# A change to a kernel

A Trainium2 kernel in raw Bass. Each change is traced through the code before it is run; then its result is given, and at the end why.

## The inputs

From the reference program:

~~~python
D_MODEL = 1024
BATCH = 1
SEQ = 512
DEPTH = 2
DEC_BATCH = 8
DEC_SEQ = 8
PAST_LEN = 512
PAGE_SIZE = 128
N_HEADS = 16
HEAD_DIM = D_MODEL // N_HEADS
N_A_LAYERS = DEPTH // 2
N_B_LAYERS = DEPTH - N_A_LAYERS
CONV_A_WIDTH = 31
FFN_CONV_WIDTH = 3
D_FF = ((8 * D_MODEL // 3 + 255) // 256) * 256
Q_BLOCK = 128
EPS = 1e-6
SB_BIAS_INIT = -7.0
kernel_name = 'yoco_conformer_stickbreak_decoder_step'
_drawn_inputs = setup_inputs
def setup_inputs(seed: int = 0) -> dict:
    key = jax.random.key(seed)
    ks = iter(jax.random.split(key, 40))
    def nrm(shape, scale):
        return jax.random.normal(next(ks), shape, jnp.float32) * scale
    def gain(shape):
        return 1.0 + nrm(shape, 0.05)
    n_pages = PAST_LEN // PAGE_SIZE
    n_used = DEC_BATCH * n_pages
    n_phys = n_used + n_used // 4
    page_table = jax.random.permutation(next(ks), n_phys)[:n_used].reshape(DEC_BATCH, n_pages).astype(jnp.int32)
    hd = N_HEADS * HEAD_DIM
    return {
        'x_prompt': nrm((BATCH, SEQ, D_MODEL), 1.0),
        'x_sample': nrm((DEC_BATCH, DEC_SEQ, D_MODEL), 1.0),
        'c_prompt': nrm((BATCH, D_MODEL), 1.0),
        'c_sample': nrm((DEC_BATCH, D_MODEL), 1.0),
        'state_conv_a': nrm((N_A_LAYERS, DEC_BATCH, CONV_A_WIDTH - 1, D_MODEL), 0.5),
        'state_ffn_conv': nrm((DEPTH, DEC_BATCH, FFN_CONV_WIDTH - 1, D_FF), 1.0),
        'cache_k': nrm((n_phys, PAGE_SIZE, N_HEADS, HEAD_DIM), 1.0),
        'cache_v': nrm((n_phys, PAGE_SIZE, N_HEADS, HEAD_DIM), 1.0),
        'page_table': page_table,
        'w_ada': nrm((DEPTH, D_MODEL, 6 * D_MODEL), D_MODEL ** -0.5),
        'b_ada': nrm((DEPTH, 6 * D_MODEL), 0.02),
        'g_pre_mix': gain((DEPTH, D_MODEL)),
        'g_post_mix': gain((DEPTH, D_MODEL)),
        'g_pre_ffn': gain((DEPTH, D_MODEL)),
        'g_post_ffn': gain((DEPTH, D_MODEL)),
        'w_a_in': nrm((N_A_LAYERS, D_MODEL, 2 * D_MODEL), D_MODEL ** -0.5),
        'w_a_dw': nrm((N_A_LAYERS, CONV_A_WIDTH, D_MODEL), CONV_A_WIDTH ** -0.5),
        'b_a_dw': nrm((N_A_LAYERS, D_MODEL), 0.02),
        'ln_a_g': gain((N_A_LAYERS, D_MODEL)),
        'ln_a_b': nrm((N_A_LAYERS, D_MODEL), 0.02),
        'w_a_out': nrm((N_A_LAYERS, D_MODEL, D_MODEL), D_MODEL ** -0.5),
        'g_kv': gain((D_MODEL,)),
        'w_kv': nrm((D_MODEL, 2 * hd), D_MODEL ** -0.5),
        'w_q': nrm((N_B_LAYERS, D_MODEL, hd), 0.5 * D_MODEL ** -0.5),
        'w_o': nrm((N_B_LAYERS, hd, D_MODEL), hd ** -0.5),
        'b_sb': SB_BIAS_INIT + nrm((N_B_LAYERS, N_HEADS), 0.1),
        'w_ffn_up': nrm((DEPTH, D_MODEL, 2 * D_FF), D_MODEL ** -0.5),
        'w_ffn_dw': nrm((DEPTH, FFN_CONV_WIDTH, D_FF), FFN_CONV_WIDTH ** -0.5),
        'b_ffn_dw': nrm((DEPTH, D_FF), 0.02),
        'w_ffn_down': nrm((DEPTH, D_FF, D_MODEL), D_FF ** -0.5),
    }
def setup_inputs(seed=0):
    import zlib
    import numpy as np
    out = dict(_drawn_inputs(seed))
    spreads = {}
    factors = {'ln_a_b': 3.499, 'b_ffn_dw': 5.696}
    for name, (base, spread) in spreads.items():
        noise = np.random.default_rng([zlib.crc32(name.encode()), seed]).standard_normal(out[name].shape)
        drawn = base * np.exp(spread * noise) if base else spread * noise
        out[name] = __import__('jax').numpy.asarray(drawn.astype(out[name].dtype))
    for name, factor in factors.items():
        out[name] = (out[name] * factor).astype(out[name].dtype)
    return out
~~~

## The kernel

This version passes the check below. Parts that the changes do not touch are left out, as marked.

~~~python
from collections import namedtuple
from contextlib import ExitStack
import numpy as np
import concourse.bass as bass
from concourse import mybir
F32 = mybir.dt.float32
F32R = mybir.dt.float32r
BF16 = mybir.dt.bfloat16
I32 = mybir.dt.int32
ALU = mybir.AluOpType
ACT = mybir.ActivationFunctionType
P = 128
D = 1024
C = D // P
TP = 512
NS, TS = 8, 8
TT = TP + NS * TS
HALF = TT // 2
HP = TP - HALF
NB = 1 + NS
DEPTH = 2
FF = 2816
FC = FF // P
FH = FC // 2
HEADS, HD = 16, 64
PAIRS = HEADS // 2
WA = 31
WF = 3
PAGE = 128
PAGES = 4
N_PHYS = 40
MODS = 6 * C
# ... lines 33 to 35 left out
LN_EXP = "natural_log_exp_and_others"
# ... lines 37 to 44 left out
ADA_TILES = 4
GROUP = ADA_TILES * 4
GROUPS = DEPTH * MODS // GROUP
PIECES = 2 * C
ADA_RING = 4
HN = 3
# ... lines 51 to 57 stand in the diff
    out = [Block("a_in", 0, u, None, 0, C, u, u) for u in range(2 * C)]
    def halves(phase, row, order):
        for h in range(2):
# ... lines 61 to 89 left out
    load, first, slot, prior = [], [], [], []
    held, used = [None] * RING, [-RING + n for n in range(RING)]
    at = {}
# ... lines 93 to 109 left out
def _banks():
# ... lines 111 to 113 left out
    for bl in BLOCKS:
# ... lines 115 to 135 left out
                holder[k] = ("single", k, singles[k])
            bank.append(k)
            drained.append(singles[k])
# ... lines 139 to 145 stand in the diff
NORM_STEPS += [(4, n, 0) for n in range(C)] + [(4, None, 1)] + [(4, n, 1) for n in range(C)]
NORM_STEPS += [(5, n, 0) for n in range(C)] + [(5, None, 1)] + [(5, n, 1) for n in range(C)]
STEP = {key: o for o, key in enumerate(NORM_STEPS)}
NORM_OF = {"a_in": 0, "a_out": 1, "k": 3, "q": 4}
# ... lines 150 to 156 left out
CHAINS = [_chain(0, 0, 2, "a_out", 0, True), _chain(0, 1, 2, "a_out", 0, False),
# ... lines 158 to 175 left out
        for out, at in ((made, k), (rounded, k - 1), (low, k - 2)):
# ... lines 177 to 187 left out
def half_cols(h):
    return h * HALF, (h + 1) * HALF
def prompt_cols(h):
    return h * HALF, min((h + 1) * HALF, TP)
def trunk_kernel(nc, x_in, c_in, par_in, b_sb_in, w_ada, w_k8, w_down, state_a, state_f,
                 cache_kt, cache_v, page_table, y_out, conv_a_p, conv_a_s, ffn_tails, k_out, v_out):
    with ExitStack() as ctx:
        cursor = [16512]
        def place(name, shape, dtype=F32, at=None):
            size = int(np.prod(shape[1:])) * (2 if dtype == BF16 else 4)
            size = (size + 31) // 32 * 32
            here = cursor[0] if at is None else at[0]
            if at is None:
                cursor[0] += size
            else:
                at[0] += size
                assert at[0] <= at[1], (name, at)
            return nc.alloc_sbuf_tensor_at(name, shape, dtype, offset=here)
# ... lines 206 to 209 left out
        def sem(name):
            return ctx.enter_context(nc.semaphore(name))
        x = place("x", [P, C, TT])
        raw_off = cursor[0]
        raw = [place(f"raw{s}", [P, FH * P]) for s in range(RING)]
# ... lines 215 to 220 stand in the diff
        bsb = place("bsb", [P, HEADS])
        bsb_sel = place("bsb_sel", [P, HEADS])
        bsb_row = place("bsb_row", [P, 1])
        one_row = place("one_row", [1, 64])
        mod = place("mod", [P, DEPTH, MODS, NB])
        a_mod = [place(f"a_mod{j}", [P, C, NB]) for j in range(2)]
        g_mod = [place(f"g_mod{j}", [P, C, NB]) for j in range(2)]
        mean_w = place("mean_w", [P, P])
# ... lines 229 to 233 left out
        eps_col = place("eps_col", [P, 1])
        rs = place("rs", [P, TT])
# ... lines 236 to 242 left out
        q_t = place("q_t", [P, PAIRS, TT], at=[y_off, y_off + C * TT * 4])
        wide = region(2 * FC * HALF * 4)
        act_hi = place("act_hi", [P, FC, HALF], F32R, at := wide())
        act_lo = place("act_lo", [P, FC, HALF], F32R, at)
        u_p = place("u_p", [P, C, WA - 1 + TP], at=(at := wide()))
# ... lines 248 to 253 stand in the diff
        att_new = place("att_new", [P, PAIRS, NS * TS], at=at)
        sp_hi = place("sp_hi", [P, KEY_COLS], F32R, at=at)
        z_seq = place("z_seq", [P, TP], at=at)
# ... lines 257 to 260 left out
        temp = region(229368 // 32 * 32 - cursor[0])
        at = temp()
        y_sq = [place(f"y_sq{j}", [P, HALF], at=at) for j in range(2)]
        y_sum = [place(f"y_sum{h}", [P, HALF], at=at) for h in range(2)]
        x_sq = place("x_sq", [P, 2, HALF], at=at)
        x_sum = place("x_sum", [P, 2, HALF], at=at)
        hn = [place(f"hn{j}", [P, HALF], at=at) for j in range(HN)]
# ... lines 268 to 279 stand in the diff
        val = place("val", [P, HALF], at=at)
        ge = place("ge", [P, HALF], at=at)
        prod = place("prod", [P, HALF], at=at)
        tails = place("tails", [P, FC, (1 + NS) * 2], at=at)
        f_state = place("f_state", [P, FC, NS * 2], at=at)
        at = temp()
# ... lines 286 to 298 left out
        ps = ctx.enter_context(nc.psum_tensor("ps", [P, 8, 512], F32))
        def slot(s):
            return ps[:, 2 * s:2 * s + 2, 0:HALF]
        def two(ap):
            return ap.rearrange("p (b t) -> p b t", b=2)
        STAT = 2
        def prm(name, index, count=1):
            return par[:, PAR[name] + index:PAR[name] + index + count]
        def seq(ap):
            return ap.rearrange("p (s t) -> p s t", s=NS)
        def seq_all(tile):
            return tile[:, :, TP:TT].rearrange("p c (s t) -> p c s t", s=NS)
        def by_seq(ap):
            return ap.unsqueeze(3).to_broadcast([P, C, NS, TS])
        s_x, s_c, s_par, s_bsb, s_pages, s_state = (
            sem(n) for n in ("x_in", "c_in", "par_in", "bsb_in", "pages_in", "conv_state_in"))
        s_fstate = sem("ffn_state_in")
        s_const = sem("constants")
        w_in = [sem(f"w_in{s}") for s in range(RING)]
        s_hi, s_lo, gemm_done = sem("w_hi_made"), sem("w_lo_made"), sem("block_multiplied")
# ... lines 319 to 324 stand in the diff
        diag_made, taps_pe = sem("tap_diagonals_made"), sem("pe_taps_added")
        sq_ready, sq_used, a_stat, a_rs = (sem(n) for n in ("sq_ready", "sq_summed", "ln_sum_done", "ln_scales"))
        a_ln = sem("ln_logarithm")
        ysq_ready, y_acc = sem("y_squared"), sem("y_sq_added")
        stat_done, ln_done, rs_ready = sem("stat_done"), sem("stat_logarithm"), sem("rs_ready")
        y_seq_scaled, y_normed, x_ready = sem("y_seq_scaled"), sem("y_normed"), sem("x_ready")
        xsq_ready, x_acc = sem("x_squared"), sem("x_sq_added")
        hn_made, hn_seq, silu_made, h_hi_ready, h_ready = (
            sem(n) for n in ("hn_made", "hn_seq_step", "silu_made", "h_hi_ready", "h_ready"))
        taps, conv_seq, conv_centred, pads_ready = (
            sem(n) for n in ("taps_added", "seq_taps_added", "conv_centred", "pads_zeroed"))
        cv_tap, conv_done, gelu_done = sem("cv_tap"), sem("conv_done"), sem("gelu_done")
        edge_put, tail_saved = sem("gate_edge_put"), sem("tail_saved")
# ... lines 338 to 356 left out
        def page_load(eng, i, t, buffer, cache, arrived):
            page = eng.value_load(pages[0:1, bass.ds(PAGES * i + t, 1)], min_val=0, max_val=N_PHYS - 1)
            eng.dma_start(buffer[t][:], cache[bass.ds(page, 1)].rearrange("a p c -> (a p) c")).then_inc(arrived[t], 16)
# ... lines 360 to 368 left out
        def wait_drained(eng, b):
            eng.wait_ge(bank_free[BANK[b]], DRAINED[b])
        @block.sync
# ... lines 372 to 380 stand in the diff
                src = w_down if bl.phase == "down" else w_k8
                if n >= RING:
                    sp.wait_ge(s_lo, n - RING + 1)
                sp.dma_start(raw[n % RING][:, 0:bl.k * P], src[bl.row]).then_inc(w_in[n % RING], 16)
            for n in range(PIECES):
                ada_piece(n)
            for n in range(RING):
# ... lines 388 to 397 stand in the diff
                weights(n)
            sp.wait_ge(s_pages, 16)
            sp.wait_ge(s_lo, O_LOAD + 1)
            sp.wait_ge(buffers_free, 1)
            for t in range(PAGES):
                page_load(sp, 0, t, k_page, cache_kt, k_in)
            for i in range(1, NS):
                sp.wait_ge(k_used, i)
                for t in range(PAGES):
                    page_load(sp, i, t, k_page, cache_kt, k_in)
            sp.wait_ge(k_used, NS)
            for n in range(O_LOAD + 2, LOADS):
                weights(n)
            for c in (N_CHAINS - 2, N_CHAINS - 1):
                lo, hi = half_cols(CHAINS[c].half)
# ... lines 413 to 417 left out
        def _(pe):
# ... lines 419 to 422 left out
            def norm_wait(norm, kb, h):
                pe.wait_ge(h_ready, STEP[norm, kb, h] + 1)
            def both_halves(b, ready=None):
                bl, s = BLOCKS[b], SLOT[LOAD[b]]
                pe.wait_ge(s_lo, LOAD[b] + 1)
                bank_wait(b)
                for kb in range(bl.k):
                    if ready is not None:
                        ready(kb)
                    for n, (w, v) in enumerate(((w_hi, h_hi), (w_hi, h_lo), (w_lo, h_hi))):
                        for h in range(2):
                            mm = pe.matmul(ps[:, 2 * BANK[b] + h, 0:HALF], lhsT=w[s][:, kb * P:(kb + 1) * P],
                                           rhs=v[:, kb, h * HALF:(h + 1) * HALF],
                                           start=(kb == 0 and n == 0), stop=(kb == C - 1 and n == 2))
                mm.then_inc(gemm_done, 1)
            def one_half(b, ready=None, kbs=None):
                bl, s = BLOCKS[b], SLOT[LOAD[b]]
                lo, hi = half_cols(bl.half)
# ... lines 441 to 446 left out
                for kb in kbs:
# ... lines 448 to 450 left out
                    for n in range(3):
                        w = (w_hi, w_hi, w_lo)[n]
                        v = ((act_hi, act_lo, act_hi) if down else (h_hi, h_lo, h_hi))[n]
                        mm = pe.matmul(ps[:, BANK[b], 0:HALF], lhsT=w[s][:, kb * P:(kb + 1) * P],
                                       rhs=v[:, at, :] if down else v[:, at, lo:hi],
                                       start=(at == 0 and n == 0), stop=(at == (FC if down else C) - 1 and n == 2))
                if bl.k - 1 in kbs:
                    mm.then_inc(gemm_done, 1)
            def stat_matmuls(src, start, stop):
                for b in range(2):
# ... lines 461 to 470 stand in the diff
                    if b - ch.ended == min(ch.y_stat, len(BLOCKS) - 1 - ch.ended):
                        pe.wait_ge(y_acc, (C - 1) * (c + 1))
                        pe.matmul(bank, lhsT=mean_w[:], rhs=y_sum[ch.half][:], start=True, stop=True)\
                            .then_inc(stat_done, 1)
                    if b - ch.ended == ch.x_stat and ch.norm is not None:
                        pe.wait_ge(x_acc, (C // 2) * (c + 1))
                        pe.matmul(bank, lhsT=mean_w[:], rhs=x_sum[:, 0, :], start=True, stop=True)\
# ... lines 478 to 487 stand in the diff
                pe.wait_ge(mod_copied, g + 1)
                if g:
                    pe.wait_ge(mod_ready, g)
                for q in range(4):
                    mm = pe.matmul(ps[:, 7, q * ADA_TILES * NB:(q + 1) * ADA_TILES * NB], lhsT=mod_t[:, q * P:(q + 1) * P],
                                   rhs=four_diag[:].rearrange("p a b -> p (a b)"), start=(q == 0), stop=True,
                                   skip_group_check=True)
                mm.then_inc(mod_turned, 1)
            def conv_taps(i):
                pe.wait_ge(pair_free[1], i + 1)
                pe.wait_ge(diag_made, PE_TAPS * (i + 1))
                if i >= 2:
                    pe.wait_ge(taps, TAP_STEPS * (i - 1))
                for k in range(PE_TAPS):
                    mm = pe.matmul(ps[:, 4 + i % 2, :], lhsT=diag[i % 2][:, k, :], rhs=u_p[:, i, k:k + TP],
# ... lines 503 to 542 stand in the diff
                if bl.phase in ("a_out", "k", "q") and (bl.pos == 0 or (bl.phase == "a_out" and bl.pos == 1)):
                    ready = lambda kb: norm_wait(NORM_OF[bl.phase], kb, bl.half)
                elif bl.phase == "up" and bl.pos == 0:
                    ready = lambda kb: norm_wait(5 if bl.layer else 2, kb, bl.half)
                elif bl.phase == "down" and bl.pos == 0:
                    ready = lambda kb: pe.wait_ge(act_ready, (2 * bl.layer + bl.half) * FC + bl.part * FH + kb + 1)
# ... lines 549 to 557 left out
            for n in range(C):
                b = V0 + n
                pe.wait_ge(s_lo, LOAD[b] + 1)
                for j in range(2):
                    kb = 2 * (n % 4) + j
                    if n < 4:
                        norm_wait(3, kb, 1)
                    for t in range(5):
# ... lines 566 to 569 left out
                        for q, (a, w) in enumerate(((h_hi, w_hi), (h_lo, w_hi), (h_hi, w_lo))):
                            mm = pe.matmul(ps[0:m, v_bank(n // 4, t), :], lhsT=a[:, kb, t * P:t * P + m],
# ... lines 572 to 749 left out
        def _(act):
            act.dma_start(c_raw[:], c_in).then_inc(s_c, 16)
            act.dma_start(par[:], par_in).then_inc(s_par, 16)
            act.wait_ge(s_c, 16)
            act.wait_ge(pads_ready, 1)
            act.activation(c_act[:, :, 0:NB], c_raw[:], ACT.Silu).then_inc(c_ready, 1)
            def split(n):
# ... lines 757 to 759 left out
                    act.wait_ge(gemm_done, PRIOR[n] + 1)
                act.activation(w_hi[SLOT[n]][:, 0:cols], raw[s][:, 0:cols], ACT.Copy).then_inc(s_hi, 1)
# ... lines 762 to 783 stand in the diff
                    act.activation(h_hi[:, :, TP:TT], hn_s[:], ACT.Copy).then_inc(h_hi_ready, 1)
                    return
                lo, hi = half_cols(h) if norm == 3 else prompt_cols(h)
                if norm == 3:
                    act.activation(h_hi[:, n, lo:hi], hn[o % HN][:, 0:hi - lo], ACT.Copy).then_inc(h_hi_ready, 1)
                else:
                    layer, at = SHIFT[norm]
                    act.activation(h_hi[:, n, lo:hi], hn[o % HN][:, 0:hi - lo], ACT.Identity,
                                   bias=mod[:, layer, at + n, 0:1]).then_inc(h_hi_ready, 1)
            def silu_step(n, h):
                o = STEP[1, n, h]
                act.wait_ge(hn_made, o + 1)
                act.activation(hn[o % HN][:], hn[o % HN][:], ACT.Silu, bias=prm("ln_a_b", n), scale=prm("ln_a_g", n))\
                    .then_inc(silu_made, 1)
            def silu_hi(n, h):
                o = STEP[1, n, h]
                act.wait_ge(silu_made, h * C + n + 1)
# ... lines 801 to 810 stand in the diff
                act.wait_ge(ada_done, PIECES * (g + 1))
                if g > 0:
# ... lines 813 to 822 stand in the diff
                    act.wait_ge(pair_free[1], i)
                act.activation(two(sig[:]), slot(0), ACT.Sigmoid).then_inc(pair_free[0], 1)
                split_ahead(2 * i)
                if i >= 2:
                    act.wait_ge(taps_pe, i - 1)
# ... lines 828 to 850 stand in the diff
                lo, hi = half_cols(h)
                act.preload_act_table_set(LN_EXP)
                act.wait_ge(stat_done, e + 1)
                act.activation(rs[:, lo:hi], ps[:, 2 * STAT + h, 0:HALF], ACT.Ln, bias=eps_col[:, 0:1]).then_inc(ln_done, 1)
                act.wait_ge(ln_done, e + 1)
                act.activation(rs[:, lo:hi], rs[:, lo:hi], ACT.Exp, scale=-0.5).then_inc(rs_ready, 1)
            def square_pair(c, p):
                lo, hi = half_cols(CHAINS[c].half)
# ... lines 859 to 861 left out
                act.activation((x_sq if p else x_sum)[:], x[:, 2 * p:2 * p + 2, lo:hi], ACT.Square).then_inc(xsq_ready, 1)
# ... lines 863 to 969 left out
            def weights(j, i):
                act.wait_ge(suffixed, 2 * i + (j + 1))
                act.activation(att[j][:], z_cols(j), ACT.Exp, bias=bsb[:, 2 * i + j:2 * i + j + 1]).then_inc(att_done, 1)
# ... lines 973 to 1035 left out
        def _(dve):
# ... lines 1037 to 1052 left out
            def bias_mod(g):
# ... lines 1054 to 1057 left out
                src = ps[:, 7, 0:GROUP * NB].rearrange("p (q t b) -> p t q b", q=4, b=NB)
                dve.wait_ge(mod_turned, g + 1)
                dve.tensor_tensor(out, src, b, ALU.add).then_inc(mod_ready, 1)
            COEF = {0: (0, 1), 2: (1, 3), 4: (0, 5), 5: (1, 7)}
            def norm_make(norm, n, h):
                o = STEP[norm, n, h]
                if norm in COEF:
                    a, count = a_mod[COEF[norm][0]], COEF[norm][1]
                    dve.wait_ge(coef_ready, count)
# ... lines 1067 to 1078 stand in the diff
                out = hn[o % HN][:, 0:hi - lo]
# ... lines 1080 to 1085 stand in the diff
                    dve.scalar_tensor_tensor(out=out, in0=x[:, n, lo:hi], scalar=scalar, in1=rs[:, lo:hi],
                                             op0=ALU.mult, op1=ALU.mult).then_inc(hn_made, 1)
            def norm_low(norm, n, h):
                o = STEP[norm, n, h]
                dve.wait_ge(h_hi_ready, o + 1)
                if n is None:
                    dve.tensor_tensor(h_lo[:, :, TP:TT], hn_s[:], h_hi[:, :, TP:TT].bitcast(F32), ALU.subtract)\
                        .then_inc(h_ready, 1)
                    return
                lo, hi = half_cols(h) if norm in (1, 3) else prompt_cols(h)
                out, high, src = h_lo[:, n, lo:hi], h_hi[:, n, lo:hi].bitcast(F32), hn[o % HN][:, 0:hi - lo]
                if norm in (1, 3):
                    dve.tensor_tensor(out, src, high, ALU.subtract).then_inc(h_ready, 1)
                else:
# ... lines 1100 to 1123 stand in the diff
                    dve.wait_ge(taps, g + max(n - 1, 0))
                whole = y[:, i, 0:TP]
                out = odd_taps[:] if n % 2 else whole
                if k == WA:
                    dve.wait_ge(taps, g + n)
                    ins = dve.tensor_tensor(whole, whole, odd_taps[:], ALU.add)
                elif n == 0:
                    ins = dve.tensor_scalar(out, u_p[:, i, k:k + TP], prm("w_a_dw", i * WA + k), prm("b_a_dw", i),
                                            ALU.mult, ALU.add)
                else:
                    if n == 1:
                        dve.wait_ge(taps_pe, i + 1)
                    ins = dve.scalar_tensor_tensor(out=out, in0=u_p[:, i, k:k + TP], scalar=prm("w_a_dw", i * WA + k),
                                                   in1=ps[:, 4 + i % 2, :] if n == 1 else out,
                                                   op0=ALU.mult, op1=ALU.add)
                ins.then_inc(taps, 1)
            early = (WA - PE_TAPS) // 2
            def early_taps(i):
                dve.wait_ge(pair_free[1], i + 1)
                for n in range(early):
                    tap(i, n)
            def late_taps(i):
# ... lines 1146 to 1164 stand in the diff
                parts = ((u_p[:, i, WA - 1:WA - 1 + HALF], ps[:, 2, 0:HALF], sig[:, 0:HALF]),
                         (u_p[:, i, WA - 1 + HALF:WA - 1 + TP], ps[:, 3, 0:HP], sig[:, HALF:TP]),
                         (u_s[:, i, :, WA - 1:WA - 1 + TS], seq(ps[:, 3, HP:HALF]), seq(sig[:, TP:TT])))
                for out, a, b in parts:
# ... lines 1169 to 1175 stand in the diff
                    early_taps(i - 1)
                    if i % 2 == 0:
                        bias_mod(i // 2)
# ... lines 1179 to 1186 left out
            bias_mod(GROUPS - 2)
            dve.wait_ge(mod_ready, GROUPS - 1)
            gate_coef(0, 0, 2 * C, "g_post_mix")
# ... lines 1190 to 1201 stand in the diff
                    if n < C:
                        norm_make(1, n, h)
                    if n >= 2:
                        norm_low(1, n - 2, h)
            def drain_y(b):
                bl = BLOCKS[b]
                m, n = y_number(bl)[1], bl.pos
                if n:
# ... lines 1210 to 1212 left out
                    dve.tensor_tensor(y_sum[bl.half][:], y_sum[bl.half][:], y_sq[n % 2][:], ALU.add).then_inc(y_acc, 1)
            def scale_pair(c, p):
                ch = CHAINS[c]
                lo, hi = half_cols(ch.half)
# ... lines 1217 to 1399 left out
                after_block(b)
        @block.gpsimd
        def _(pool):
# ... lines 1403 to 1409 stand in the diff
            pool.memset(neg_ones_f[:], -1.0).then_inc(s_const, 1)
            pool.memset(ident[:], 1.0).then_inc(s_const, 1)
            pool.memset(mask[:], -1e30).then_inc(s_const, 1)
# ... lines 1413 to 1418 left out
            pool.affine_select(out=ident[:], in_=ident[:], compare_op=ALU.is_equal, fill=0.0, base=0,
                               pattern=[[-1, P]], channel_multiplier=1).then_inc(s_const, 1)
            pool.affine_select(out=mask[:], in_=mask[:], compare_op=ALU.is_ge, fill=0.0, base=0, pattern=[[-1, P]],
# ... lines 1422 to 1428 stand in the diff
            m3 = mask_new[:].rearrange("p (s q) -> p s q", s=NS)
            for n, (base, cm, pattern) in enumerate(((-1, -1, [[TS, NS], [1, TS]]), (0, 1, [[-TS, NS], [0, TS]]),
                                                     (TS - 1, -1, [[TS, NS], [0, TS]]))):
# ... lines 1432 to 1438 left out
            pool.affine_select(out=bsb_sel[:], in_=bsb_sel[:], compare_op=ALU.is_ge, fill=0.0, base=0,
                               pattern=[[-TS, HEADS]], channel_multiplier=1).then_inc(s_const, 1)
# ... lines 1441 to 1447 stand in the diff
            def first_half(layer):
                g0 = 2 * layer * FC
# ... lines 1450 to 1453 left out
                for i in range(FC):
                    b = FIRST["up", layer, 0] + 2 * i
                    wait_drained(pool, b)
                    pool.tensor_copy(tails[:, i, 0:2], g_pad[(g0 + i) % 2][:, HALF:HALF + WF - 1]).then_inc(tail_saved, 1)
# ... lines 1458 to 1574 left out
    w_ada = v["w_ada"].reshape(DEPTH, C, P, GROUPS // DEPTH, 2, C * P).transpose(0, 3, 1, 4, 2, 5).reshape(-1, P, C * P)
# ... lines 1576 to 1607 left out
~~~

## The check

Each version is built for the chip and then run in the instruction-level simulator with its race detector on. The run must end, and the outputs must be finite and agree with the reference within bounds. A version can fail by a data race, a semaphore race, a deadlock, NaN or inf, wrong values, a read of memory that it has not written, or a refusal by the build. The simulator fills memory that was never written with NaN and refuses most reads of bytes that still belong to an earlier tile.

## Change 1, to the kernel above

~~~diff
--- before.py
+++ after.py
@@ -51,7 +51,6 @@
 PE_TAPS = 6
 CONSTS = 21
 TAP_STEPS = WA - PE_TAPS + 1
-SEQ_STEPS = 3
 RING = 3
 Block = namedtuple("Block", "phase layer unit half part k row pos")
 def _blocks_in_order():
@@ -139,7 +138,7 @@
         free.append(need)
     return bank, free, drained
 BANK, FREE, DRAINED = _banks()
-NORM_STEPS = [(0, None, 1)] + [(0, n, h) for n in range(C) for h in range(2)]
+NORM_STEPS = [(0, 0, None), (0, None, 1)] + [(0, n, None) for n in range(1, C)]
 NORM_STEPS += [(1, n, h) for h in range(2) for n in range(C)]
 NORM_STEPS += [(2, n, 0) for n in range(C)] + [(2, None, 1)] + [(2, n, 1) for n in range(C)]
 NORM_STEPS += [(3, n, h) for h in range(2) for n in range(C)]
@@ -215,6 +214,7 @@
         w_off = cursor[0]
         w_hi = [place(f"w_hi{s}", [P, FH * P], F32R) for s in range(RING)]
         w_lo = [place(f"w_lo{s}", [P, FH * P], F32R) for s in range(RING)]
+        h_off = cursor[0]
         h_hi = place("h_hi", [P, C, TT], F32R)
         h_lo = place("h_lo", [P, C, TT], F32R)
         par = place("par", [P, N_PAR])
@@ -248,6 +248,10 @@
         u_s = place("u_s", [P, C, NS, WA - 1 + TS], at=at)
         c_raw = place("c_raw", [P, C, NB], at=at)
         ada_w = [place(f"ada_w{s}", [P, C * P], at=at) for s in range(ADA_RING)]
+        ada_first = ada_w + [place(f"ada_h{j}", [P, C * P], at=[h_off + j * C * P * 4, h_off + (j + 1) * C * P * 4])
+                             for j in range(9)]
+        first_at = wide()
+        ada_first += [place(f"ada_u{j}", [P, C * P], at=first_at) for j in range(3)]
         diag = [place(f"diag{s}", [P, PE_TAPS, P], at=at) for s in range(2)]
         k_t = place("k_t", [P, PAIRS, TT], at=(at := wide()))
         v_n = place("v_n", [P, 5, D], at=at)
@@ -268,12 +272,14 @@
         hn_s = place("hn_s", [P, C, NS * TS], at=at)
         shared = at[0] - temp()[0]
         s_prod = place("s_prod", [P, NS, TS, WA], at=temp())
+        h_first = place("h_first", [P, 2, TP], at=temp())
         sq = place("sq", [P, 2, TT], at=temp(4 * HALF * 4))
         sig = place("sig", [P, TT], at=(at := temp(shared)))
         odd_taps = place("odd_taps", [P, TP], at=at)
         mod_t = place("mod_t", [P, 4 * P], at=at)
         c_act = place("c_act", [P, C, 32], at=at)
         mu = place("mu", [P, TT], at=temp(shared))
+        x_first = place("x_first", [P, TT], at=temp(shared))
         g_pad = [place(f"g_pad{j}", [P, WF - 1 + HALF], at=(at if j else (at := temp(shared)))) for j in range(2)]
         g_seq = [place(f"g_seq{j}", [P, NS, WF - 1 + TS], at=at) for j in range(2)]
         cv = place("cv", [P, HALF], at=at)
@@ -319,6 +325,9 @@
         pair_free = [sem(f"bank_pair_free{s}") for s in range(2)]
         bank_free = [sem(f"bank_free{s}") for s in range(8)]
         ada_in = [sem(f"ada_in{s}") for s in range(ADA_RING)]
+        ada_first_in = [sem(f"ada_first_in{n}") for n in range(PIECES)]
+        first_sq, first_acc, x_scaled, seq_made = (
+            sem(n) for n in ("first_x_squared", "first_x_sq_added", "first_x_scaled", "seq_products_made"))
         c_ready, ada_done, mod_ready, coef_ready = (
             sem(n) for n in ("c_silu", "ada_piece_done", "mod_ready", "coefficients"))
         mod_copied, mod_turned = sem("mod_rows_copied"), sem("mod_transposed")
@@ -372,9 +381,11 @@
         def _(sp):
             sp.dma_start(x[:], x_in).then_inc(s_x, 16)
             def ada_piece(n):
-                if n >= ADA_RING:
-                    sp.wait_ge(ada_done, n - (ADA_RING - 1))
+                if n < PIECES:
+                    sp.dma_start(ada_first[n][:], w_ada[n]).then_inc(ada_first_in[n], 16)
+                    return
                 s = n % ADA_RING
+                sp.wait_ge(ada_done, n - (ADA_RING - 1))
                 sp.dma_start(ada_w[s][:], w_ada[n]).then_inc(ada_in[s], 16)
             def weights(n):
                 bl = BLOCKS[LOAD_FIRST[n]]
@@ -388,10 +399,10 @@
                 weights(n)
             piece = PIECES
             for n in range(RING, RING + 2 * C):
-                weights(n)
                 for _ in range(PIECES // 4):
                     ada_piece(piece)
                     piece += 1
+                weights(n)
             for n in range(piece, PIECES * GROUPS):
                 ada_piece(n)
             for n in range(RING + 2 * C, O_LOAD + 2):
@@ -461,10 +472,6 @@
                     mm = pe.matmul(ps[:, 2 * STAT + b, 0:HALF], lhsT=mean_w[:], rhs=src[:, b * HALF:(b + 1) * HALF],
                                    start=start, stop=stop)
                 return mm
-            def squares_sum(k):
-                for n in range(C):
-                    pe.wait_ge(sq_ready, C * k + n + 1)
-                    stat_matmuls(sq[:, n % 2, :], n == 0, n == C - 1).then_inc(sq_used, 1)
             def chain_stats(b):
                 for c, ch in enumerate(CHAINS):
                     bank = ps[:, 2 * STAT + ch.half, 0:HALF]
@@ -478,10 +485,14 @@
                             .then_inc(stat_done, 1)
             def ada_piece(n):
                 s, kb, h = n % ADA_RING, n % PIECES // 2, n % 2
-                pe.wait_ge(ada_in[s], 16 * (n // ADA_RING + 1))
+                if n < PIECES:
+                    pe.wait_ge(ada_first_in[n], 16)
+                else:
+                    pe.wait_ge(ada_in[s], 16 * ((n - PIECES) // ADA_RING + 1))
+                w = ada_first[n] if n < PIECES else ada_w[s]
                 for j in range(2):
                     t = 2 * h + j
-                    mm = pe.matmul(ps[32 * t:32 * t + 32, 6, :], lhsT=c_act[:, kb, :], rhs=ada_w[s][:, j * 512:(j + 1) * 512],
+                    mm = pe.matmul(ps[32 * t:32 * t + 32, 6, :], lhsT=c_act[:, kb, :], rhs=w[:, j * 512:(j + 1) * 512],
                                    start=(kb == 0), stop=(kb == C - 1), skip_group_check=True)
                 mm.then_inc(ada_done, 1)
             def turn_group(g):
@@ -503,40 +514,51 @@
                                    start=(k == 0), stop=(k == PE_TAPS - 1))
                 mm.then_inc(taps_pe, 1)
             pe.wait_ge(s_const, CONSTS)
-            squares_sum(0)
             pe.wait_ge(c_ready, 1)
             for n in range(PIECES):
+                if n == PIECES // 2:
+                    pe.wait_ge(first_acc, C - 1)
+                    stat_matmuls(x_first, True, True).then_inc(a_stat, 1)
                 ada_piece(n)
             turn_group(0)
-            n = PIECES
+            piece = PIECES
             for i in range(C):
                 for s in range(2):
-                    both_halves(2 * i + s, (lambda kb: norm_wait(0, kb, 1)) if i + s == 0 else None)
-                    if s == 0 and i % 2 == 0 and i:
-                        turn_group(i // 2)
-                    for n in range(n, n + PIECES // 4):
-                        ada_piece(n)
-                    n += 1
+                    for _ in range(PIECES // 4):
+                        ada_piece(piece)
+                        piece += 1
                     if s == 0 and i:
                         conv_taps(i - 1)
-            turn_group(GROUPS - 2)
-            last = range(PIECES * (GROUPS - 1), PIECES * GROUPS)
-            for n in last[0:2]:
+                    if i + s == 0:
+                        pe.wait_ge(h_ready, STEP[0, None, 1] + 1)
+                    both_halves(2 * i + s, (lambda kb: norm_wait(0, kb, None)) if i + s == 0 else None)
+                    if s == 1 and i % 2 == 1:
+                        turn_group((i + 1) // 2)
+            conv_taps(C - 1)
+            def mean_sum(n):
+                if n == 0:
+                    pe.wait_ge(pair_free[0], C)
+                pe.wait_ge(taps, TAP_STEPS * (n + 1))
+                pe.wait_ge(conv_seq, n + 1)
+                for h in range(2):
+                    mm = pe.matmul(ps[:, h, 0:HALF], lhsT=mean_w[:], rhs=y[:, n, h * HALF:(h + 1) * HALF],
+                                   start=(n == 0), stop=(n == C - 1))
+                if n == C - 1:
+                    mm.then_inc(a_stat, 1)
+            for n in range(C - 3):
+                mean_sum(n)
+            for n in range(piece, PIECES * GROUPS):
                 ada_piece(n)
-            conv_taps(C - 1)
-            for n in last[2:7]:
-                ada_piece(n)
-            pe.wait_ge(a_rs, 1)
-            pe.wait_ge(taps, TAP_STEPS * (C - 1) + 2)
-            for n in range(C):
-                pe.wait_ge(taps, TAP_STEPS * (n + 1))
-                pe.wait_ge(conv_seq, SEQ_STEPS * (n + 1))
-                mm = stat_matmuls(y[:, n, :], n == 0, n == C - 1)
-            mm.then_inc(a_stat, 1)
-            for n in last[7:]:
-                ada_piece(n)
-            pe.wait_ge(a_rs, 2)
-            squares_sum(1)
+            for n in range(C - 3, C):
+                mean_sum(n)
+            for h in range(2):
+                for p in range(C // 2):
+                    pe.wait_ge(sq_ready, h * (C // 2) + p + 1)
+                    pair = two(sq[:, p % 2, :])
+                    for j in range(2):
+                        mm = pe.matmul(ps[:, 2 * STAT + h, 0:HALF], lhsT=mean_w[:], rhs=pair[:, j, :],
+                                       start=(p + j == 0), stop=(p == C // 2 - 1 and j == 1))
+                    mm.then_inc(sq_used, 1)
             def next_block(b):
                 bl = BLOCKS[b]
                 ready = None
@@ -762,22 +784,12 @@
             def split_ahead(b):
                 if b in NEXT_LOAD and NEXT_LOAD[b] not in LATE:
                     split(NEXT_LOAD[b])
-            def ln_scale(k):
-                act.preload_act_table_set(LN_EXP)
-                act.wait_ge(sq_used, C * (k + 1))
-                act.activation(two(rs[:]), slot(STAT), ACT.Ln, bias=eps_col[:, 0:1]).then_inc(a_ln, 1)
-                act.wait_ge(a_ln, k + 1)
-                act.activation(rs[:], rs[:], ACT.Exp, scale=-0.5).then_inc(a_rs, 1)
-            def squares(k, src, ready=None):
-                for n in range(C):
-                    if ready is not None:
-                        act.wait_ge(ready, n + 1)
-                    if n >= 2:
-                        act.wait_ge(sq_used, k * C + n - 1)
-                    act.activation(sq[:, n % 2, :], src[:, n, :], ACT.Square).then_inc(sq_ready, 1)
             def h_step(norm, n, h):
                 o = STEP[norm, n, h]
                 act.wait_ge(hn_made, o + 1)
+                if norm == 0 and n is not None:
+                    act.activation(h_hi[:, n, 0:TP], h_first[:, n % 2, :], ACT.Copy).then_inc(h_hi_ready, 1)
+                    return
                 if norm == 4:
                     act.wait_ge(gemm_done, Q0 if h else K1)
                 if n is None:
@@ -801,10 +813,17 @@
                 lo, hi = half_cols(h)
                 act.activation(h_hi[:, n, lo:hi], hn[o % HN][:], ACT.Copy).then_inc(h_hi_ready, 1)
             act.wait_ge(s_const, CONSTS)
+            act.wait_ge(s_x, 16)
+            for n in range(C):
+                if n >= 3:
+                    act.wait_ge(first_acc, n - 2)
+                act.activation(sq[:, n % 2, :] if n else x_first[:], x[:, n, :], ACT.Square).then_inc(first_sq, 1)
+            act.preload_act_table_set(LN_EXP)
+            act.wait_ge(a_stat, 1)
+            act.activation(two(rs[:]), slot(STAT), ACT.Ln, bias=eps_col[:, 0:1]).then_inc(a_ln, 1)
+            act.wait_ge(a_ln, 1)
+            act.activation(rs[:], rs[:], ACT.Exp, scale=-0.5).then_inc(a_rs, 1)
             act.wait_ge(s_par, 16)
-            act.wait_ge(s_x, 16)
-            squares(0, x)
-            ln_scale(0)
             for n in range(RING):
                 split(n)
             def copy_group(g):
@@ -813,10 +832,20 @@
                     act.wait_ge(mod_turned, g)
                 act.activation(mod_t[:], ps[:, 6, :], ACT.Copy).then_inc(mod_copied, 1)
             copy_group(0)
-            h_step(0, None, 1)
-            for n in range(C):
-                for h in range(2):
-                    h_step(0, n, h)
+            for norm, n, h in NORM_STEPS[0:C + 1]:
+                h_step(norm, n, h)
+            def seq_products(i):
+                act.wait_ge(pair_free[1], i + 1)
+                if i:
+                    act.wait_ge(conv_seq, i)
+                for k in range(WA):
+                    out, src, w = s_prod[:, :, :, k], u_s[:, i, :, k:k + TS], prm("w_a_dw", i * WA + k)
+                    if k == 0:
+                        ins = act.activation(out, src, ACT.Identity, bias=prm("b_a_dw", i), scale=w)
+                    else:
+                        ins = act.activation(out, src, ACT.Copy, scale=w)
+                ins.then_inc(seq_made, 1)
+            act.wait_ge(s_state, 16)
             for i in range(C):
                 act.wait_ge(gemm_done, 2 * i + 1)
                 if i > 0:
@@ -828,23 +857,45 @@
                 for k in range(PE_TAPS):
                     act.activation(diag[i % 2][:, k, :], ident[:], ACT.Copy, scale=prm("w_a_dw", i * WA + k))\
                         .then_inc(diag_made, 1)
+                if i:
+                    seq_products(i - 1)
                 split_ahead(2 * i + 1)
                 if i % 2 == 1:
                     copy_group((i + 1) // 2)
-            act.wait_ge(a_stat, 1)
-            act.activation(two(mu[:]), slot(STAT), ACT.Copy).then_inc(a_rs, 1)
-            squares(1, y, ready=conv_centred)
-            act.preload_act_table_set(LN_EXP)
-            act.wait_ge(sq_used, 2 * C)
-            act.activation(two(rs[:]), slot(STAT), ACT.Ln, bias=eps_col[:, 0:1]).then_inc(a_ln, 1)
-            act.wait_ge(a_ln, 2)
-            act.activation(rs[:], rs[:], ACT.Exp, scale=-0.5).then_inc(a_rs, 1)
-            for h in range(2):
+            seq_products(C - 1)
+            def ln_square(h, p):
+                q = h * (C // 2) + p
+                lo, hi = half_cols(h)
+                act.wait_ge(conv_centred, q + 1)
+                if q >= 2:
+                    act.wait_ge(sq_used, q - 1)
+                act.activation(two(sq[:, p % 2, :]), y[:, 2 * p:2 * p + 2, lo:hi], ACT.Square).then_inc(sq_ready, 1)
+            def ln_scale(h):
+                lo, hi = half_cols(h)
+                act.preload_act_table_set(LN_EXP)
+                act.wait_ge(sq_used, (h + 1) * (C // 2))
+                act.activation(rs[:, lo:hi], ps[:, 2 * STAT + h, 0:HALF], ACT.Ln, bias=eps_col[:, 0:1]).then_inc(a_ln, 1)
+                act.wait_ge(a_ln, 2 + h)
+                act.activation(rs[:, lo:hi], rs[:, lo:hi], ACT.Exp, scale=-0.5).then_inc(a_rs, 1)
+            def ln_silu(h):
                 for n in range(C + 1):
                     if n < C:
                         silu_step(n, h)
                     if n:
                         silu_hi(n - 1, h)
+            act.wait_ge(a_stat, 2)
+            for h in range(2):
+                lo, hi = half_cols(h)
+                act.activation(mu[:, lo:hi], ps[:, h, 0:HALF], ACT.Copy).then_inc(a_rs, 1)
+            for p in range(C // 2):
+                ln_square(0, p)
+            ln_square(1, 0)
+            ln_scale(0)
+            for p in range(1, C // 2):
+                ln_square(1, p)
+            ln_silu(0)
+            ln_scale(1)
+            ln_silu(1)
             copy_group(GROUPS - 1)
             def stat_scale(c, what):
                 e, h = STAT_AT[c, what], CHAINS[c].half
@@ -1067,12 +1118,12 @@
                 if n is None:
                     layer, at = SHIFT[norm]
                     t = hn_s[:].rearrange("p c (s t) -> p c s t", s=NS)
-                    k = 3 * sorted(COEF).index(norm)
+                    k = 2 * sorted(COEF).index(norm) - 1
                     dve.tensor_tensor(hn_s[:], x[:, :, TP:TT], rs[:, TP:TT].unsqueeze(1).to_broadcast([P, C, TT - TP]),
                                       ALU.mult).then_inc(hn_seq, 1)
-                    dve.wait_ge(hn_seq, 2 * k // 3 + 1)
+                    dve.wait_ge(hn_seq, k + 1)
                     dve.tensor_tensor(t, t, by_seq(a[:, :, 1:NB]), ALU.mult).then_inc(hn_seq, 1)
-                    dve.wait_ge(hn_seq, 2 * k // 3 + 2)
+                    dve.wait_ge(hn_seq, k + 2)
                     dve.tensor_tensor(t, t, by_seq(mod[:, layer, at:at + C, 1:NB]), ALU.add).then_inc(hn_made, 1)
                     return
                 lo, hi = half_cols(h) if norm in (1, 3) else prompt_cols(h)
@@ -1080,6 +1131,7 @@
                 if o >= HN:
                     dve.wait_ge(h_ready, o - HN + 1)
                 if norm == 1:
+                    dve.wait_ge(a_rs, 4 + h)
                     dve.tensor_tensor(out, y[:, n, lo:hi], rs[:, lo:hi], ALU.mult).then_inc(hn_made, 1)
                 else:
                     scalar = prm("g_kv", n) if norm == 3 else a[:, n, 0:1]
@@ -1100,24 +1152,46 @@
                     layer, at = SHIFT[norm]
                     dve.scalar_tensor_tensor(out=out, in0=src, scalar=mod[:, layer, at + n, 0:1], in1=high,
                                              op0=ALU.add, op1=ALU.subtract).then_inc(h_ready, 1)
-            dve.wait_ge(s_par, 16)
+            dve.wait_ge(s_x, 16)
+            for n in range(1, C):
+                dve.wait_ge(first_sq, n + 1)
+                if n > 1:
+                    dve.wait_ge(first_acc, n - 1)
+                dve.tensor_tensor(x_first[:], x_first[:], sq[:, n % 2, :], ALU.add).then_inc(first_acc, 1)
+            dve.wait_ge(a_rs, 1)
+            for p in range(2):
+                c = slice(p * C // 2, (p + 1) * C // 2)
+                dve.tensor_tensor(y[:, c, :], x[:, c, :], rs[:].unsqueeze(1).to_broadcast([P, C // 2, TT]), ALU.mult)\
+                    .then_inc(x_scaled, 1)
             for n in range(RING):
                 split(n)
+            dve.wait_ge(s_par, 16)
             bias_mod(0)
             dve.wait_ge(mod_ready, 1)
             scale_coef(0, 0, C, "g_pre_mix")
-            dve.wait_ge(a_rs, 1)
-            norm_make(0, None, 1)
-            norm_make(0, 0, 0)
+            dve.wait_ge(x_scaled, 2)
+            dve.wait_ge(coef_ready, 1)
+            def first_make(n):
+                if n >= 2:
+                    dve.wait_ge(h_ready, STEP[0, n - 2, None] + 1)
+                dve.tensor_scalar(h_first[:, n % 2, :], y[:, n, 0:TP], a_mod[0][:, n, 0:1], mod[:, 0, n, 0:1],
+                                  ALU.mult, ALU.add).then_inc(hn_made, 1)
+            def first_low(n):
+                dve.wait_ge(h_hi_ready, STEP[0, n, None] + 1)
+                dve.tensor_tensor(h_lo[:, n, 0:TP], h_first[:, n % 2, :], h_hi[:, n, 0:TP].bitcast(F32), ALU.subtract)\
+                    .then_inc(h_ready, 1)
+            first_seq = hn_s[:].rearrange("p c (s t) -> p c s t", s=NS)
+            first_make(0)
+            dve.tensor_tensor(first_seq, seq_all(y), by_seq(a_mod[0][:, :, 1:NB]), ALU.mult).then_inc(hn_seq, 1)
+            first_low(0)
+            dve.wait_ge(hn_seq, 1)
+            dve.tensor_tensor(first_seq, first_seq, by_seq(mod[:, 0, 0:C, 1:NB]), ALU.add).then_inc(hn_made, 1)
+            first_make(1)
             norm_low(0, None, 1)
-            norm_make(0, 0, 1)
-            norm_low(0, 0, 0)
-            for n in range(1, C):
-                norm_make(0, n, 0)
-                norm_low(0, n - 1, 1)
-                norm_make(0, n, 1)
-                norm_low(0, n, 0)
-            norm_low(0, C - 1, 1)
+            for n in range(2, C):
+                first_make(n)
+                first_low(n - 1)
+            first_low(C - 1)
             def tap(i, n):
                 g, k = TAP_STEPS * i, PE_TAPS + n
                 if g + n:
@@ -1146,19 +1220,9 @@
                 for n in range(early, TAP_STEPS):
                     tap(i, n)
             def seq_conv(i):
-                rows = u_s[:, i, :, 0:TS]
-                windows = bass.AP(tensor=rows.tensor, offset=rows.offset,
-                                  ap=[list(rows.ap[0]), list(rows.ap[1]), list(rows.ap[2]), [1, WA]])
-                w = prm("w_a_dw", i * WA, WA).unsqueeze(1).unsqueeze(2).to_broadcast([P, NS, TS, WA])
-                done = SEQ_STEPS * i
-                if i:
-                    dve.wait_ge(conv_seq, done)
-                dve.tensor_tensor(s_prod[:], windows, w, ALU.mult).then_inc(conv_seq, 1)
-                dve.wait_ge(conv_seq, done + 1)
+                dve.wait_ge(seq_made, i + 1)
                 dve.tensor_reduce(out=seq(y[:, i, TP:TT]), in_=s_prod[:], axis=mybir.AxisListType.X, op=ALU.add)\
                     .then_inc(conv_seq, 1)
-                dve.wait_ge(conv_seq, done + 2)
-                dve.tensor_scalar(y[:, i, TP:TT], y[:, i, TP:TT], prm("b_a_dw", i), None, ALU.add).then_inc(conv_seq, 1)
             def glu(i):
                 dve.wait_ge(pair_free[0], i + 1)
                 dve.wait_ge(gemm_done, 2 * i + 2)
@@ -1169,7 +1233,6 @@
                     ins = dve.tensor_tensor(out, a, b, ALU.mult)
                 ins.then_inc(pair_free[1], 1)
             dve.wait_ge(pads_ready, 2)
-            dve.wait_ge(s_state, 16)
             for i in range(C):
                 split_ahead(2 * i)
                 if i:
@@ -1190,12 +1253,15 @@
             scale_coef(1, 0, 4 * C, "g_pre_ffn")
             gate_coef(1, 0, 5 * C, "g_post_ffn")
             scale_coef(0, 1, C, "g_pre_mix")
-            dve.wait_ge(a_rs, 2)
             dve.wait_ge(taps, TAP_STEPS * C)
-            for n in range(C):
-                dve.wait_ge(conv_seq, SEQ_STEPS * (n + 1))
-                dve.tensor_tensor(y[:, n, :], y[:, n, :], mu[:], ALU.subtract).then_inc(conv_centred, 1)
-            dve.wait_ge(a_rs, 3)
+            dve.wait_ge(conv_seq, C)
+            for h in range(2):
+                lo, hi = half_cols(h)
+                dve.wait_ge(a_rs, 2 + h)
+                for p in range(C // 2):
+                    t = y[:, 2 * p:2 * p + 2, lo:hi]
+                    dve.tensor_tensor(t, t, mu[:, lo:hi].unsqueeze(1).to_broadcast([P, 2, HALF]), ALU.subtract)\
+                        .then_inc(conv_centred, 1)
             dve.wait_ge(conv_centred, C)
             for h in range(2):
                 for n in range(C + 2):
@@ -1403,7 +1469,6 @@
             pool.memset(c_act[:], 0.0).then_inc(pads_ready, 1)
             pool.dma_start(bsb[:], b_sb_in.partition_broadcast(P)).then_inc(s_bsb, 16)
             pool.dma_start(pages[:], page_table).then_inc(s_pages, 16)
-            pool.dma_start(u_s[:, :, :, 0:WA - 1].rearrange("p c s t -> p (c s) t"), state_a).then_inc(s_state, 16)
             pool.memset(eps_col[:], EPS).then_inc(s_const, 1)
             pool.memset(mean_w[:], 1.0 / D).then_inc(s_const, 1)
             pool.memset(one_row[:], 1.0).then_inc(s_const, 1)
@@ -1422,7 +1487,6 @@
                                channel_multiplier=1).then_inc(s_const, 1)
             pool.affine_select(out=four_diag[:], in_=four_diag[:], compare_op=ALU.is_equal, fill=0.0, base=0,
                                pattern=[[-32, ADA_TILES], [-1, NB]], channel_multiplier=1).then_inc(s_const, 1)
-            pool.memset(u_p[:, :, 0:WA - 1], 0.0).then_inc(pads_ready, 1)
             pool.wait_ge(s_const, 10)
             pool.tensor_copy(tri_r[:], tri_f[:]).then_inc(s_const, 1)
             pool.tensor_copy(neg_ones_r[:], neg_ones_f[:]).then_inc(s_const, 1)
@@ -1441,7 +1505,9 @@
             pool.wait_ge(s_const, 20)
             pool.affine_select(out=bsb_sel[:], in_=bsb_sel[:], compare_op=ALU.is_ge, fill=0.0, base=TS - 1,
                                pattern=[[TS, HEADS]], channel_multiplier=-1).then_inc(s_const, 1)
-            pool.wait_ge(s_state, 16)
+            pool.wait_ge(ada_done, PIECES)
+            pool.dma_start(u_s[:, :, :, 0:WA - 1].rearrange("p c s t -> p (c s) t"), state_a).then_inc(s_state, 16)
+            pool.memset(u_p[:, :, 0:WA - 1], 0.0).then_inc(pads_ready, 1)
             pool.wait_ge(pair_free[1], C)
             pool.dma_start(conv_a_p, u_p[:, :, TP:TP + WA - 1]).then_inc(conv_stored, 16)
             pool.dma_start(conv_a_s, u_s[:, :, :, TS:TS + WA - 1].rearrange("p c s t -> p (c s) t")).then_inc(conv_stored, 16)
~~~

### Trace

1. The hunks in order.
   - `SEQ_STEPS` goes.
   - Norm 0 has 9 steps instead of 17: `(0,0,None)`, `(0,None,1)`, `(0,1..7,None)`.
   - `h_off` is recorded. `ada_first` has 16 buffers: 4 `ada_w`, 9 on h_hi/h_lo, 3 at the start of `wide()`.
   - `h_first` and `x_first` are scratch in `temp`. New semaphores: `ada_first_in`, `first_sq`, `first_acc`, `x_scaled`, `seq_made`.
   - SP: the first 16 pieces have no wait; later pieces precede each weight load.
   - PE: `squares_sum` goes; one statistic falls between pieces 7 and 8; pieces and `conv_taps` precede the blocks; `turn_group` follows them; the mean goes to banks 0 and 1, the squares to banks 4 and 5.
   - ACT: new first squares, `seq_products`, LayerNorm by halves.
   - DVE: sums of squares, x scaled into y, `first_make`/`first_low`, a one-step `seq_conv`, centring by halves, new `hn_seq` counts.
   - Pool: the state DMA and the u_p pad memset wait for `ada_done`; its `s_state` wait goes.

2. Addresses. One piece is 1024*4 = 4096 bytes. h_hi and h_lo are 8*576*4 = 18432 each, 36864 together, exactly 9*4096. The three `ada_u` take 12288 bytes inside u_p, whose size is 8*542*4 = 17344. `first_at` is its own cursor, so `diag` keeps its `at`. In temp: y_sq, y_sum, x_sq and x_sum fill 0 to 9216, hn 9216 to 12672, hn_s 12672 to 14720 (`shared`). h_first is 0 to 4096, sq 4608 to 9216, s_prod 0 to 7936. x_first shares 2304 bytes with sig and mu; c_act starts 6400 bytes after `shared`, clear of it.

3. Can a write reach an `ada_first` buffer before PE has read it? h_hi is first written after `act.wait_ge(hn_made, o + 1)`, which follows `coef_ready`, `mod_ready`, `mod_turned` and so all 16 pieces; h_lo follows h_hi. The u_p pads wait `pool.wait_ge(ada_done, PIECES)`. glu's u_p writes follow a block that follows the pieces. `ada_done` sits on the second matmul only; the Trainium skill, in its TensorE page, states that matmuls complete in program order. Closed.

4. Ring. Piece 16 goes to ada_w[0] after ada_done >= 13, so piece 0 is read; piece 20 waits 17, so piece 16 is read. PE waits ada_in[0] >= 16 for piece 16, 32 for piece 20, and 16*(79//4+1) = 320 for piece 95, the twentieth DMA on ada_in[3]. The counts agree.

5. First statistics. ACT writes x_first for n=0, then sq[n%2]. n=3 waits first_acc 1 (slot 1 freed by n=1); n=7 waits 5. DVE n=1 waits first_sq 2, and later n wait first_acc n-1 for the read after write. PE waits first_acc 7 and writes banks 4 and 5 while the open groups are in bank 6. ACT waits a_stat 1, and `a_rs` becomes 1. PE needs c_ready, which ACT gives before this, and SP's pieces have no wait: no cycle.

6. Norm 0 counts. hn_made: first_make(0) 1, sequence add 2, first_make(1) 3, ..., first_make(7) 9. ACT follows NORM_STEPS in the same order. h_ready: first_low(0) 1, norm_low(None) 2, first_low(1) 3, ..., 9. first_make(2) waits h_ready 1 before reusing slot 0, and that count follows both readers. first_make(3) waits 3, which first_low(1) gave in the previous trip. PE waits 2 for the sample columns, then kb+2. The in-place sequence add is protected by hn_seq 1.

7. Does `hn_seq` still agree later? Norm 0 adds one. Norm 2: k = 1, waits 2 and 3; norm 4: k = 3, waits 4 and 5; norm 5: k = 5, waits 6 and 7. Each norm adds two, so the values match.

8. Removed `s_state` waits. DVE glu writes only the last 8 columns of u_s, while Pool later stores columns 8 to 37, which include DMA bytes. Is that store ordered after the load? ACT executes `act.wait_ge(s_state, 16)` before its first sigmoid; glu waits pair_free[0]; Pool waits pair_free[1] >= 8. The chain closes it. DVE's own `pads_ready` wait of 2 still covers the u_p pads, and PE reaches them through pair_free[1].

9. `seq_products(i)` waits pair_free[1] >= i+1, so glu(i) has filled u_s. From i=1 it waits conv_seq >= i, so the reduction of i-1 has read s_prod. h_first is finished before pair_free[1] rises, since PE needed all of h_ready first. The bias enters once, in k=0. `seq_made` rises on the last of 31 ACT instructions; the PSUM page of the Trainium skill states that ScalarE's queue is strict FIFO and that an attached update fires on completion. Per-partition scales on Copy are also the form `diag` uses. The sums are those of the old product and reduce.

10. Cycle in the conv loop? PE trip i=1: pieces 24 to 27, conv_taps(0) (needs glu(0) and diag of 0), block 2, pieces 28 to 31, block 3, turn_group(1). copy_group(1) needs ada_done 32, reached before block 3, and the split ahead of it needs gemm_done no later than block 3. That is why turn_group must follow block 3, and it does. Pieces for block n come after SP's weights(n+2), which waits s_lo n, that is load n-1, split after block n-4; the PE is already past it. DVE's bias_mod(1) at i=2 waits mod_turned 2, given at the end of i=1. Trip i=7 ends with turn_group(4): mod_copied 5, mod_ready 4 from bias_mod(0..3). seq_products(i-1) in ACT trip i needs glu(i-1) and seq_conv(i-2), both owed by earlier DVE trips. The lines that place glu, late_taps and seq_conv in the DVE loop are left out; either order within a trip supports these waits.

11. The mean. PE waits pair_free[0] >= 8 before banks 0 and 1, so every sigmoid has drained them; each n waits taps 26(n+1) and conv_seq n+1. Pieces 80 to 95 in between use bank 6, already copied (mod_copied 5). a_stat reaches 2; ACT writes mu over sig, whose readers are finished. DVE centres y after a_rs 2 and 3, which follow all PE reads of y. The next user of banks 0 and 1 is an a_out block, whose first matmul waits h_ready after a_rs 4, so the mu copies are over.

12. Squares. q runs 0 to 7; q=4 reuses sq slot 0 after sq_used 3, the release of q=2. conv_centred q+1 matches DVE's h-then-pair order. PE's bank 4 is free because mean_sum waited all taps. ln_scale(0) reads bank 4 at sq_used 4 while PE writes bank 5. a_rs totals 4 and 5 match `4 + h`; a_ln 2 and 3 match. s_prod under sq was last read before conv_seq 8, which precedes centring. ACT's later x_sum over sq follows ln_scale(1), hence sq_used 8. DVE h=0 needs only ln_silu(0), which precedes ln_scale(1): no cycle.

13. A remaining doubt: hidden lines could hold an old constant for h_ready or read y's bytes early; the printed uses go through STEP. The semaphore total cannot be formed. The riskiest new accesses are the piece loads onto h_hi, h_lo and u_p, closed by `pool.wait_ge(ada_done, PIECES)` and the `hn_made` chain. No fault was found, so the forecast is that the version passes.

Verdict before the run: it passes the check (chance of passing: 86 in 100).

### Result

The version passed the check. It also gave the right result on a Trainium2 chip.

## Why change 1 passed

A near version deadlocked:

~~~text
DeadlockException: Deadlock detected!
simulate(): machine quiescent with 39 timeline(s) still parked — deadlock:
  Core 0: PE waits for SP, SP waits for PE.
  Core 0: PE is stuck at I-1513 (Matmult, kernel.py:495): ada_in0 (Sem124) is 16 and must 
~~~

From that version to this one:

~~~diff
--- before.py
+++ after.py
@@ -489,5 +489,5 @@
                     pe.wait_ge(ada_first_in[n], 16)
                 else:
-                    pe.wait_ge(ada_in[s], 16 * (n // ADA_RING))
+                    pe.wait_ge(ada_in[s], 16 * ((n - PIECES) // ADA_RING + 1))
                 w = ada_first[n] if n < PIECES else ada_w[s]
                 for j in range(2):
~~~

Likely weak place, confirmed by the near run: the PE's wait on the ring semaphores. Pieces 0 to 15 now arrive on `ada_first_in[n]`, so `ada_in[s]` starts counting only at piece 16. The old formula, `16 * (n // ADA_RING + 1)`, was right when every piece used `ada_in`; now the base must be shifted. The line `pe.wait_ge(ada_in[s], 16 * ((n - PIECES) // ADA_RING + 1))` does that: 16 for piece 16, 320 for piece 95, equal to the increments SP has made.

The near version waits for `16 * (n // ADA_RING)`. For piece 16 that is 64, while SP has issued one transfer that raises `ada_in[0]`, and the message shows `ada_in0` at 16. The next transfer into slot 0, piece 20, waits in SP for `ada_done` to reach 17. The PE has finished 16 pieces and cannot give the seventeenth. This is the cycle the message names: PE waits for SP, SP waits for PE. The printed message breaks off before the required value; 64 comes from the code.

The deciding rule comes from the code: a wait must not ask for more than the increments that can be made before it. The message confirms it. This version also ran correctly on the chip.

The trace in hindsight. Step 4 decided it: it counts the ring from piece 16 and finds that `ada_in` and its waits agree up to 320. One slip, in step 6: "PE waits 2 for the sample columns, then kb+2". For kb 1 to 7 that is right, but `norm_wait(0, 0, None)` waits for 1, since `(0, 0, None)` is the first entry of `NORM_STEPS`; the earlier wait for 2 covers it. Step 10 rests partly on left-out lines: the split waits and the order inside the DVE loop. The pass settles its question of a cycle, in the simulator and in a chip run, along with the hidden `h_ready` constants of step 13.

To carry over. When the first loads of a ring move to semaphores of their own, recount every later wait on the ring's semaphores from the first load that still increments them, and compare the first wait with the increments that can precede it.
